# A change to a kernel

A Trainium2 kernel in Tile for eight cores. Each change is traced through the code before it is run; then its result is given, and at the end why.

## The inputs

From the reference program:

~~~python
D_MODEL = 1024
BATCH = 1
SEQ = 512
DEPTH = 2
N_MIXERS = 2
N_A_LAYERS = (DEPTH + 1) // 2
N_B_LAYERS = DEPTH // 2
D_FF = 2816
CHUNK = 128
A_INNER = D_MODEL
A_GROUPS = 8
A_GROUP_DIM = A_INNER // A_GROUPS
B_HEADS = 16
B_HEAD_DIM = D_MODEL // B_HEADS
Q_BLOCK = 128
RMS_EPS = 1e-6
LN_EPS = 1e-5
kernel_name = "hybrid_gmlp_stickbreak_macaron"
_drawn_inputs = setup_float32
def setup_float32(seed: int = 0) -> dict:
    key = jax.random.key(0)
    ks = jax.random.split(key, 16)
    f32 = jnp.float32
    def dense(k, shape, fan_in):
        return jax.random.normal(k, shape, f32) * (fan_in ** -0.5)
    x = jax.random.normal(ks[0], (BATCH, SEQ, D_MODEL), f32)
    norm_pre = 1.0 + 0.05 * jax.random.normal(ks[1], (DEPTH, 3, D_MODEL), f32)
    norm_post = 1.0 + 0.05 * jax.random.normal(ks[2], (DEPTH, 3, D_MODEL), f32)
    ffn_w_gate = dense(ks[3], (DEPTH, 2, D_MODEL, D_FF), D_MODEL)
    ffn_w_up = dense(ks[4], (DEPTH, 2, D_MODEL, D_FF), D_MODEL)
    ffn_w_down = dense(ks[5], (DEPTH, 2, D_FF, D_MODEL), D_FF)
    a_w_in = dense(ks[6], (N_A_LAYERS, D_MODEL, 2 * A_INNER), D_MODEL)
    a_ln_g = 1.0 + 0.05 * jax.random.normal(ks[7], (N_A_LAYERS, A_INNER), f32)
    a_w_s = dense(ks[8], (N_A_LAYERS, A_GROUPS, CHUNK, CHUNK), CHUNK)
    a_b_s = 1.0 + 0.1 * jax.random.normal(ks[9], (N_A_LAYERS, A_GROUPS, CHUNK), f32)
    a_w_out = dense(ks[10], (N_A_LAYERS, A_INNER, D_MODEL), A_INNER)
    b_w_qkv = dense(ks[11], (N_B_LAYERS, D_MODEL, 3 * D_MODEL), D_MODEL)
    b_w_o = dense(ks[12], (N_B_LAYERS, D_MODEL, D_MODEL), D_MODEL)
    return {"x": x, "norm_pre": norm_pre, "norm_post": norm_post,
            "ffn_w_gate": ffn_w_gate, "ffn_w_up": ffn_w_up, "ffn_w_down": ffn_w_down,
            "a_w_in": a_w_in, "a_ln_g": a_ln_g, "a_w_s": a_w_s, "a_b_s": a_b_s,
            "a_w_out": a_w_out, "b_w_qkv": b_w_qkv, "b_w_o": b_w_o}
def setup_float32(seed=0):
    import zlib
    import numpy as np
    out = dict(_drawn_inputs(seed))
    spreads = {}
    factors = {}
    for name, (base, spread) in spreads.items():
        noise = np.random.default_rng([zlib.crc32(name.encode()), seed]).standard_normal(out[name].shape)
        drawn = base * np.exp(spread * noise) if base else spread * noise
        out[name] = __import__('jax').numpy.asarray(drawn.astype(out[name].dtype))
    for name, factor in factors.items():
        out[name] = (out[name] * factor).astype(out[name].dtype)
    return out
def setup_inputs():
    return {k: jnp.asarray(v).astype(jnp.bfloat16) for k, v in setup_float32(0).items()}
~~~

## The kernel

This version passes the check below. Parts that the changes do not touch are left out, as marked.

~~~python
import heapq
from contextlib import ExitStack
import ml_dtypes
import numpy as np
from concourse import bass, mybir
ALL = ("core_a", "core_b", "hbm")
BF = mybir.dt.bfloat16
F32 = mybir.dt.float32
I32 = mybir.dt.int32
ACT = mybir.ActivationFunctionType
ALU = mybir.AluOpType
MAGIC = float(0x5F370000)
B0, B1 = 4.97153618, -3.32579193
KAPPA = 7.0
G8 = [list(range(8))]
def input_shard_spec():
    return {
        "ffn_w_gate": (None, None, None, ALL),
        "ffn_w_up": (None, None, None, ALL),
        "ffn_w_down": (None, None, ALL, None),
        "a_ln_g": (None, ALL),
        "a_w_s": (None, ALL, None, None),
        "a_b_s": (None, ALL, None),
        "a_w_out": (None, ALL, None),
        "b_w_o": (None, ALL, None),
    }
PE, AC, DV, PL = "pe", "ac", "dv", "pl"
LAT = {PE: 200, AC: 165, DV: 130, PL: 130}
DMA_LEAD, DMA_TAIL = 370, 330
ACT_SWITCH = 1283
HEAD_LOADS = 11650.0
# ... lines 32 to 38 stand in the diff
        now = max(now, TUNE.get("first" + group, FIRST[group]))
        for ns in pieces:
            while True:
                hit = [e for s, e in sends if s < now + ns + 150 and e + 50 > now]
                if not hit:
                    break
                now = max(hit) + 60
            out.append(now)
            now += ns + 60
    return out
FIRST = {"G": 12000.0, "F1": 18000.0, "F2": 50000.0, "A": 62000.0, "F3": 80000.0}
def cdve(n):
    return 69 + n / 0.96
def cact(n):
    return 52 + n / 1.2
def cpe(k, n):
    return k * max(27.0, n / 1.94)
class Slot:
    def __init__(self, res):
        self.res, self.idx, self.left, self.readers = res, None, 0, []
class Task:
    __slots__ = ("eng", "dur", "fn", "succ", "ndep", "lat", "acq", "rel", "prio", "ready", "fset", "seq", "end", "start", "name", "dma", "pred", "key")
class Sched:
    def __init__(self, units):
        self.tasks, self.units, self.level, self.key = [], units, 0.0, ""
    def add(self, eng, dur, fn, deps=(), lat=None, acq=(), rel=(), ready=0.0, fset=None, name="", dma=0):
        t = Task()
        t.dma, t.pred = dma, [d for d in deps if d is not None]
        t.eng, t.dur, t.fn, t.lat, t.fset, t.name = eng, dur, fn, LAT[eng] if lat is None else lat, fset, name
        t.acq, t.rel, t.ready, t.succ, t.ndep, t.prio = list(acq), list(rel), ready, [], 0, self.level
        t.key = f"{self.key}.{name}{eng}"
        t.prio = TUNE.get(t.key, t.prio)
# ... lines 71 to 80 left out
    def run(self):
# ... lines 82 to 84 left out
        wait = {e: [] for e in busy}
# ... lines 86 to 97 left out
        while events:
# ... lines 99 to 105 left out
            for e in busy:
# ... lines 107 to 125 left out
                if pick.fset and pick.fset != loaded:
                    dur += ACT_SWITCH
                    loaded = pick.fset
                pick.start, pick.end = now, now + dur
                busy[e] = pick.end
                if pick.dma:
                    load = pick.name == "load"
                    dma_free = max(pick.end + (LOAD_LEAD - 60 if load else DMA_LEAD), dma_free) + pick.dma
                    pick.lat = dma_free + (LOAD_TAIL if load else DMA_TAIL) - pick.end
                    if not load:
# ... lines 136 to 174 left out
class K:
    def __init__(self, tc, ins, outs, es):
# ... lines 177 to 193 left out
        self.turn = [0] * 4
# ... lines 195 to 276 left out
    def ffn_pieces(self, f):
# ... lines 278 to 285 left out
        for i, n in enumerate((128, 128, 96)):
# ... lines 287 to 289 left out
        if self.pacing:
            self.nc.gpsimd.memset(dst[0:1, 0:1, 0:1] if len(dst.shape) == 3 else dst[0:1, 0:1], 0.0)
        e.dma_start(out=dst, in_=src)
    def g_pieces(self, pid):
        ins, wp = self.ins, self.wp
        w = ins["a_w_in"][0]
        half = lambda k0, o, at: lambda e: self.paced(
            e, self.win[:, k0:k0 + 4, o:o + 128], w[k0 * 128:k0 * 128 + 512, bass.ds(pid * 128 + at, 128)].rearrange("(k p) f -> p k f", p=128))
        return [half(k0, o, at) for o, at in ((128, 1024), (0, 0)) for k0 in (0, 4)] + [
            lambda e: self.paced(e, self.wsr[:], ins["a_w_s"][0, 0]),
            lambda e: self.paced(e, self.bsb[:], ins["a_b_s"][0, 0:1, :].broadcast_to([128, 128])),
            lambda e: self.paced(e, self.lng[:], ins["a_ln_g"][0].rearrange("(p o) -> p o", o=1)),
            lambda e: self.paced(e, self.wout[:], ins["a_w_out"][0]),
        ]
    def a_pieces(self, pid):
        ins, wp = self.ins, self.wp
        w = ins["b_w_qkv"][0]
        out = []
        for i in range(3):
            for k0 in (0, 4):
                out.append(lambda e, i=i, k0=k0: self.paced(
                    e, self.wqkv[:, k0:k0 + 4, i * 128:(i + 1) * 128],
                    w[k0 * 128:k0 * 128 + 512, bass.ds(pid * 128 + i * 1024, 128)].rearrange("(k p) f -> p k f", p=128)))
        out.append(lambda e: self.paced(e, self.wo[:], ins["b_w_o"][0]))
        return out
    def xchg(self, c, dst, src, deps, name, **pat):
        return self.xchg_parts(c, [(dst, src, deps)], name, 40 if name[0:2] == "st" else 730, **pat)[0]
    def xchg_parts(self, c, parts, name, dma, **pat):
        sem = self.cc.sems[2 * c + self.turn[c] % 2]
        self.turn[c] += 1
        sent = []
        def go(dst, src):
            sent.append(self.cc.remote_dma_broadcast_einops(dst, src(), remote_sem=sem, **pat))
            if len(sent) == len(parts):
                self.cc.wait_inc(sem, sum(sent), acquire=[dst for dst, _, _ in parts])
        return [self.S.add(PL, 150, lambda dst=dst, src=src: go(dst, src), deps, name=name, dma=dma) for dst, src, deps in parts]
    def idle(self, n):
        def go():
            for _ in range(n):
                self.nc.tensor.matmul(self.banks["u"][0][:, 0:256], self.zero[:, 0:128], self.zero[:], start=True, stop=True)
        return go
    def rsqrt(self, x, p, dep):
        r = self.sb([p, 1], F32, f"r{p}", 8)
        g = self.nc.gpsimd
        return r, self.S.add(PL, 505, lambda: g.tensor_tensor(r()[:], x()[:], self.mhalf[0:p, :], ALU.pow), [dep], name="pow")
    def pick(self, key, default):
        e = TUNE.get(f"{self.S.key}/{key}", default)
        return e, {PE: self.nc.tensor, AC: self.nc.scalar, DV: self.nc.vector, PL: self.nc.gpsimd}[e]
    def copy(self, key, default, n, out, src, deps, rel=(), name=""):
        e, h = self.pick(key, default)
        if e == AC:
            return self.S.add(AC, cact(n), lambda: h.copy(out(), src()), deps, rel=rel, name=name)
        return self.S.add(DV, cdve(n), lambda: h.tensor_copy(out(), src()), deps, rel=rel, name=name)
    def rms(self, src, deps, rel, tag):
        e = self.pick("rms" + tag, DV)[0]
        if e == PL:
            return self.rms_pool(src, deps, rel)
        nc, S, v = self.nc, self.S, self.nc.vector
        sq = self.sb([128, 8, 16], BF, "sq", 4)
# ... lines 349 to 396 left out
    def post(self, c, n, final=False):
# ... lines 398 to 404 left out
        a = S.add(PE, 220, red, [*self.R[c]], acq=[T], name=f"fT{c}")
# ... lines 406 to 409 left out
        e, fh = (DV, v) if held else self.pick("fr", DV)
        b = S.add(e, cdve(128) if e == DV else 411, lambda: fh.tensor_tensor(fg()[:], fg()[:], r(), ALU.mult), [k, b], rel=held, name="fr")
# ... lines 412 to 418 left out
    def pre(self, c, n):
# ... lines 420 to 422 left out
        hg = self.sb([128, 8, 16], F32, "hg", 4)
        e, eh = self.pick("hg", PL)
        b = S.add(e, cdve(128) if e == DV else 411, lambda: eh.tensor_tensor(hg()[:], h[:], self.gT[:, 0, n, :].unsqueeze(2).broadcast_to([128, 8, 16]), ALU.mult), [self.H[c]], name="hg")
        xn = self.sb([128, 8, 16], BF, "xn", 4)
        e, xh = (DV, v) if held else self.pick("xn", DV)
        k = S.add(e, cdve(128) if e == DV else 411, lambda: xh.tensor_tensor(xn()[:], hg()[:], r(), ALU.mult), [k, b], rel=held, name="xn")
        xt = self.xt[c]
        src = lambda: xn()[:].rearrange("p b c -> p (b c)")
        if True:
            self.X[c] = self.xchg(c, xt[:], src, [k], f"ag{c}", repeat="R p (k r) -> S p (k R r)", sizes={"r": 16})
            self.xk[c] = lambda kt: xt[:, kt * 128:(kt + 1) * 128]
        else:
            self.X[c] = self.xchg(c, xt[:], src, [k], f"ag{c}", repeat="R p f -> S p (R f)")
# ... lines 436 to 455 left out
    def head_loads(self):
# ... lines 457 to 462 left out
        for i, k in enumerate(("norm_pre", "norm_post")):
# ... lines 464 to 466 left out
        for i, piece in enumerate(p):
# ... lines 468 to 481 left out
    def paced_loads(self, starts):
# ... lines 483 to 485 left out
        if starts:
            for piece, (key, ns), at in zip(todo, [((g, i), ns) for g, p in LOADS for i, ns in enumerate(p)], starts, strict=True):
                self.loads[key] = S.add(PL, 60, lambda piece=piece: piece(nc.sync), ready=at - LOAD_LEAD, name="load", dma=ns)
    def head_gains(self):
# ... lines 490 to 501 left out
        self.X, self.xk, self.R, self.H, self.kdone = {}, {}, {}, {}, {}
# ... lines 503 to 512 left out
    def head_chunk(self, c):
# ... lines 514 to 526 left out
        for hf in range(2):
            sl = Slot("g")
            def tr(hf=hf, sl=sl):
                ps = self.ps(sl, 512, BF)
                for k in range(4):
                    kt = hf * 4 + k
                    nc.tensor.transpose(ps[:, k * 128:(k + 1) * 128], xs()[:, kt * 128:(kt + 1) * 128], self.ident[:])
            b = S.add(PE, cpe(4, 128), tr, [a], acq=[sl])
            if hf == 0:
# ... lines 536 to 547 left out
    def F(self, f, c, tanh=False, ready=(0,) * 6, after=(), last=False):
# ... lines 549 to 551 left out
        x, g, u = Slot(TUNE.get(f"{S.key}/xbank", "g")), Slot("g"), Slot("u")
# ... lines 553 to 566 left out
        def act(n, p, dst, k, rel, tag, *dep):
# ... lines 568 to 571 left out
            return S.add(AC, cact(n), lambda: nc.scalar.activation(dst()[:], p(), ACT.Silu), [k, *dep, *after], rel=rel, fset="silu", name="silu" + tag)
# ... lines 573 to 581 left out
        for i, ks in enumerate(halves):
# ... lines 583 to 585 left out
        for j in range(2):
            for i, ks in enumerate(halves):
# ... lines 588 to 591 left out
        for i, ks in enumerate(halves):
            a = S.add(PE, cpe(4, 96), mmx(self.wu[f], 96, ks), [a, sxk, *ld(*((6, 7) if i else (4, 5)))], ready=ready[1 + i], name=f"ux{f}{c}")
        b = mul(96, lambda: hx[:, 0:96], lambda: sx()[:], lambda: self.ps(x, 192)[:, 96:192], [a, sxk], [x], "hx")
        tx = Slot(TUNE.get(f"{S.key}/tbank", "s"))
        b = S.add(PE, 66, lambda: nc.tensor.transpose(self.ps(tx, 128, BF), hx[:], self.ident[:]), [b], acq=[tx], name=f"tx{f}{c}")
        ht = self.sb([128, 128], BF, "ht", 2)
        b = self.copy("ht", AC, 128, lambda: ht()[:], lambda: self.ps(tx, 128, BF), [b], [tx], "ht")
        for j in range(2):
            for i, ks in enumerate(halves):
                sl = u2 if j else u
                a = S.add(PE, cpe(4, 128), mms(self.wu[f], sl, j, ks), [a], acq=[sl] if i == 0 and (j == 0 or last) else [], ready=ready[1 + i], name=f"u{f}{c}")
            if j == 0:
                early = a
        hm = self.sb([128, 256], BF, "hm", 4)
        if last:
            e = mul(128, lambda: hm()[:, 0:128], lambda: sg()[:, 0:128], lambda: self.ps(u, 128), [early, s], [u], "hm")
            a = mul(128, lambda: hm()[:, 128:256], lambda: sg()[:, 128:256], lambda: self.ps(u2, 256)[:, 128:256], [a, s], [u2], "hm2")
        else:
            e = a = mul(256, lambda: hm()[:], lambda: sg()[:], lambda: self.ps(u, 256), [a, s], [u], "hm")
        order = (0, 1, 2) if f == 0 else (2, 0, 1)
        mine = lambda j: ht()[:] if j == 2 else hm()[:, j * 128:(j + 1) * 128]
        def down(cols, d):
            return [lambda i=i, j=j: nc.tensor.matmul(self.ps(d, cols.stop - cols.start), mine(j), self.wd[f][:, j, cols], start=i == 0, stop=i == 2) for i, j in enumerate(order)]
        ready = [ready[3 + j] for j in order]
        self.scatter(c, down, cpe(1, 512), [[(e, a, b)[j]] for j in order], last=last, ready=ready, loads=ld(*(8 + j for j in order)))
    def scatter(self, c, mm, cost, deps, ready=(0,) * 3, loads=(None,) * 3, last=False):
        nc, S = self.nc, self.S
        pt = self.sb([128, 1024], BF, f"pt{c}", 1)
        w = 256 if last else 512
        parts, dep = [], None
        for i in range(1024 // w):
            d, cols = Slot("d"), slice(i * w, (i + 1) * w)
            for j, fn in enumerate(mm(cols, d)):
                dep = S.add(PE, cost * w / 512, fn, [loads[j], dep, *deps[j]], acq=[] if j else [d], ready=ready[j], name=f"d{c}")
            e = self.copy(f"pt{i}", AC, w, lambda cols=cols: pt()[:, cols], lambda d=d: self.ps(d, w), [dep], [d], f"pt{i}")
            parts.append((self.recv[c][:, cols], lambda cols=cols: pt()[:, cols], [e]))
        pat = dict(rearrange="R (S r) f -> S (R r) f")
        if last:
            self.R[c] = [self.xchg_parts(c, parts[:3], f"rs{c}", 200, **pat), self.xchg_parts(0, parts[3:], f"rs{c}", 200, **pat)]
        else:
            self.R[c] = self.xchg_parts(c, parts, f"rs{c}", 380, **pat)
    def proj_out(self, c, yT, w, *dep):
        nc = self.nc
        self.scatter(c, lambda cols, d: [lambda: nc.tensor.matmul(self.ps(d, 512), yT()[:], w[:, cols], start=True, stop=True)], cpe(1, 512), [[*dep, self.loads.get(("A", 6) if w is self.wo else ("G", 7))]])
    def table(self, func, fset, after):
        nc = self.nc
        junk = self.sb([1, 1], F32, "tj", 2)
        return self.S.add(AC, 60, lambda: nc.scalar.activation(junk()[:], self.onesf[0:1, 0:1], func), after, fset=fset, name="table")
    def g_setup(self):
        nc, wp, S = self.nc, self.wp, self.S
        sl = Slot("s")
        a = S.add(PE, 80, lambda: nc.tensor.transpose(self.ps(sl, 128, BF), self.wsr[:], self.ident[:]), [self.loads.get(("G", 4))], acq=[sl])
        a = S.add(DV, cdve(128), lambda: nc.vector.tensor_tensor(self.wsT[:], self.ps(sl, 128, BF), self.trilT[:], ALU.mult), [a], rel=[sl])
        self.gset = S.add(DV, 70, lambda: nc.vector.tensor_copy(self.lngf[:], self.lng[:]), [a, self.loads.get(("G", 5)), self.loads.get(("G", 6))])
    def G(self, c, after=()):
        nc, v, S = self.nc, self.nc.vector, self.S
        xk, X = self.xk[c], self.X[c]
        gv, gu = Slot("g"), Slot("u")
        def vmm(ks):
            for kt in ks:
                nc.tensor.matmul(self.ps(gv, 128), xk(kt), self.win[:, kt, 128:256], start=kt == 0, stop=kt == 7)
        def umm(ks):
            for kt in ks:
                nc.tensor.matmul(self.ps(gu, 128), self.win[:, kt, 0:128], xk(kt), start=kt == 0, stop=kt == 7)
        vg = self.sb([128, 128], F32, "vg", 4)
        ug = self.sb([128, 128], F32, "ug", 4)
        st = self.sb([128, 6], F32, "st", 4)
# ... lines 659 to 662 left out
        a = S.add(AC, cact(128), lambda: nc.scalar.activation(vg()[:], self.ps(gv, 128), ACT.Gelu), [a, *after], rel=[gv], fset="gelu", name="gelu")
        a = S.add(DV, cdve(128), lambda: v.bn_stats(st()[:], vg()[:]), [a])
        sta = self.sta[c]
        a = self.xchg(c, sta[:], lambda: st()[:], [a], f"st{c}", repeat="R p f -> S p (R f)")
        b = S.add(PE, cpe(4, 128), lambda: umm(lo), [X, *ld(2)], acq=[gu], name=f"uu{c}")
        b = S.add(PE, cpe(4, 128), lambda: umm(hi), [b, *ld(3)], name=f"uu{c}")
        b = S.add(AC, cact(128), lambda: nc.scalar.activation(ug()[:], self.ps(gu, 128), ACT.Gelu), [b, *after], rel=[gu], fset="gelu", name="gelu")
# ... lines 670 to 679 left out
        a = S.add(PE, 66, lambda: nc.tensor.matmul(self.ps(sl, 128), vn()[:], self.wsT[:], start=True, stop=True), [a, self.gset], acq=[sl], name=f"S{c}")
# ... lines 681 to 698 left out
    def A(self, c):
        nc, v, S = self.nc, self.nc.vector, self.S
        xk, X = self.xk[c], self.X[c]
        bank = [Slot(TUNE.get(f"A{c}/{n}bank", "g")) for n in "qk"] + [Slot(TUNE.get(f"A{c}/vbank", "d"))]
# ... lines 703 to 716 left out
        kd = self.copy("kd", AC, 128, lambda: kT[:, n - 128:n], lambda: self.ps(bank[1], 128), [pk], [bank[1]], "kd")
        q0 = S.add(AC, cact(128), lambda: nc.scalar.activation(qz[0:64, 0, :], self.ps(bank[0], 128)[0:64], ACT.Copy, scale=0.125), [pq], rel=[bank[0]])
        if self.pick("q1", AC)[0] == AC:
            q1 = S.add(AC, cact(128), lambda: nc.scalar.activation(qz[64:128, 1, :], self.ps(bank[0], 128)[64:128], ACT.Copy, scale=0.125), [pq], rel=[bank[0]])
        else:
            q1 = S.add(DV, cdve(128), lambda: v.tensor_scalar(qz[64:128, 1, :], self.ps(bank[0], 128)[64:128], 0.125, None, ALU.mult), [pq], rel=[bank[0]])
        vd = self.copy("vd", AC, 128, lambda: vv[:], lambda: self.ps(bank[2], 128), [pv], [bank[2]], "vd")
        self.kdone[c] = (kd, vd)
        aT = self.sb([128, 2, 512], BF, "aT", 3)
        ad = []
        for h in range(2):
# ... lines 728 to 738 left out
            a = S.add(PE, cpe(1, n) + 66, zmm, [(q0, q1)[h], *[self.kdone[i][0] for i in range(c + 1)]], acq=[z], name=f"z{c}")
# ... lines 740 to 752 left out
        e0 = self.copy("o0", DV, 128, lambda: oT()[0:64, :], lambda: self.ps(o, 256)[0:64, 0:128], [a], [o], "oT")
        e1 = self.copy("o1", DV, 128, lambda: oT()[64:128, :], lambda: self.ps(o, 256)[64:128, 128:256], [a], [o], "oT")
        self.proj_out(c, oT, self.wo, e0, e1)
    def final_setup(self):
# ... lines 757 to 764 left out
        def load():
            for cb in range(8):
                nc.sync.dma_start(out=self.g4[16 * cb:16 * cb + 16, :], in_=self.ins["norm_post"][1, 2:3, cb * 128:(cb + 1) * 128].broadcast_to([16, 128]))
        S.add(PL, 0, load, ready=92000)
        S.add(DV, 135, lambda: nc.vector.tensor_scalar(self.g4f[:], self.g4[:], 0.5, None, ALU.mult), ready=100000)
    def rows_res(self, c):
# ... lines 771 to 773 left out
        a = S.add(PE, 280, lambda: nc.tensor.matmul(self.ps(sl, 128), h[:].rearrange("p k r -> p (k r)"), self.identf[:], start=True, stop=True), [self.H[c]], acq=[sl], name="hr")
# ... lines 775 to 777 left out
    def final_cols(self, c):
        nc, v, S = self.nc, self.nc.vector, self.S
        hb, k = self.post(c, 5, final=True)
        T = Slot("t")
        o = self.sb([128, 128], BF, "rows", 3)
        k = S.add(PE, 66, lambda: nc.tensor.transpose(self.ps(T, 128, BF), hb()[:].rearrange("p k r -> p (k r)"), self.ident[:]), [k], acq=[T], name="ft")
        a = self.copy("ft", AC, 128, lambda: o()[:], lambda: self.ps(T, 128, BF), [k], [T], "ft")
        fin = self.xt[c]
        a = self.xchg(c, fin[:], lambda: o()[:], [a], f"fin{c}", repeat="R (c r) f -> S (R r) (c f)", sizes={"r": 16})
        S.add(PL, 0, lambda: nc.sync.dma_start(out=self.out[0, c * 128:(c + 1) * 128, :], in_=fin[:]), [a], lat=2000)
    def final_rows(self, c):
        nc, v, S = self.nc, self.nc.vector, self.S
        recv = self.recv[c]
        T = Slot("t")
        def red(cbs):
            for cb in cbs:
                nc.tensor.matmul(self.ps(T, 128), self.seld[:, cb, :], recv[:, cb * 128:(cb + 1) * 128], start=cb == 0, stop=cb == 7)
        a = S.add(PE, 6 * 66, lambda: red(range(6)), self.R[c][0], acq=[T], name=f"fT{c}")
        a = S.add(PE, 2 * 66, lambda: red(range(6, 8)), [a, *self.R[c][1]], name=f"fT{c}")
        junk = self.sb([128, 128], BF, "fj", 1)
        part = self.sb([128, 1], F32, "fp", 1)
        k = S.add(AC, cact(128) + 93, lambda: nc.scalar.activation(junk()[:], self.ps(T, 128), ACT.Square, accum_out=part()[:]), [a], rel=[T])
        fg = self.sb([128, 128], F32, "fgr", 1)
        b = S.add(DV, cdve(128), lambda: v.tensor_tensor(fg()[:], self.ps(T, 128), self.g4f[:], ALU.mult), [a], rel=[T])
        sl = Slot("s")
        k = S.add(PE, 110, lambda: nc.tensor.matmul(self.ps(sl, 1), self.mod16[:], part()[:], start=True, stop=True), [k], acq=[sl], name="fs")
        ms = self.sb([128, 1], F32, "fms", 1)
        k = S.add(DV, 69, lambda: v.tensor_scalar(ms()[:], self.ps(sl, 1), 1e-6, None, ALU.add), [k], rel=[sl])
        r, k = self.rsqrt(ms, 128, k)
        o = self.sb([128, 128], BF, "fo", 1)
        k = S.add(DV, cdve(128), lambda: v.scalar_tensor_tensor(o()[:], fg()[:], r()[:, 0:1], self.h4[:], ALU.mult, ALU.add), [k, b, self.HR[c]])
        fin = self.xt[c]
        for hf, (e, ch) in enumerate(((nc.sync, c), (nc.scalar, 1))):
            cols = slice(hf * 512, (hf + 1) * 512)
            (a,) = self.xchg_parts(ch, [(fin[:, cols], lambda hf=hf: o()[hf * 64:(hf + 1) * 64, :], [k])], f"fin{c}", 380, repeat="R (c r) f -> S (R r) (c f)", sizes={"r": 16})
            S.add(PL if hf == 0 else AC, 0, lambda e=e, cols=cols: e.dma_start(out=self.out[0, c * 128:(c + 1) * 128, cols], in_=fin[:, cols]), [a], lat=2000)
def build(k, starts):
    C = range(4)
    S = k.S = Sched({r: len(b) for r, b in k.banks.items()})
    k.turn = [0] * 4
    k.ndiag = 0
    def at(level, key, fn, *a, **kw):
        S.level, S.key = level + TUNE.get("@" + key, 0.0), key
        return fn(*a, **kw)
    NORM, MIX = 2000, 1000
    at(5000, "table0", k.table, ACT.Silu, "silu", [])
    at(2999.5, "head", k.head_gains)
    for c in C:
        at(3000 - c, f"head{c}", k.head_chunk, c)
    at(2990, "rows", k.head_rows)
    at(3000, "load", k.paced_loads, starts)
    at(2980, "gset", k.g_setup)
    at(3500, "pad", k.pads)
    gel = []
    def F(f, c, **kw):
        at(-10 * f - c, f"F{f}{c}", k.F, f, c, **kw)
    for c in C:
        F(0, c, tanh=c == 3, ready=(5400, 6500, 8380, 9170, 9970, 10570))
        last_silu = k.silu if c < 3 else last_silu
        at(NORM - c, f"N0{c}", k.N, c, 0)
    tg = at(4000, "table1", k.table, ACT.Gelu, "gelu", [last_silu])
    for c in C:
        at(MIX - c, f"G{c}", k.G, c, after=[tg])
        gel.append(k.gelu)
        at(NORM - c, f"N1{c}", k.N, c, 1)
    ts = at(4000, "table2", k.table, ACT.Silu, "silu", gel)
    for c in C:
        F(1, c, tanh=c == 0, after=[ts] if c else ())
        at(NORM - c, f"N2{c}", k.N, c, 2)
    for c in C:
        F(2, c)
        at(NORM - c, f"N3{c}", k.N, c, 3)
    for c in C:
        at(MIX - c, f"A{c}", k.A, c)
        at(NORM - c, f"N4{c}", k.N, c, 4)
    k.HR = {}
    at(0, "fset", k.final_setup)
    for c in C:
        F(3, c, last=c == 3)
        if c == 3:
            at(-100, "hr", k.rows_res, c)
        at(NORM - c, f"N5{c}", k.final_rows if c == 3 else k.final_cols, c)
def kernel(tc, ins, outs):
    with ExitStack() as es:
        k = K(tc, ins, outs, es)
        nc = tc.nc
        k.head_loads()
        k.a_setup()
        k.tiles()
        shared = [t[:] for t in (*k.xt, *k.recv, *k.sta)]
        with tc.collective(replica_groups=G8, shared_outs=shared, sems=8) as cc:
            k.cc = cc
            build(k, None)
            k.S.run()
            build(k, place_loads(k.S.sends))
            k.S.run()
            k.S.fill(k.idle, "u")
            E = mybir.EngineType
            with tc.manual_schedule(engines={E.PE, E.Activation, E.DVE, E.Pool, E.SP}):
                k.consts()
                k.consts2()
                k.late_consts()
                k.a_fill()
                k.S.emit()
~~~

## The check

Each version is built for the chip and then run in the instruction-level simulator with its race detector on. The run must end, and the outputs must be finite and agree with the reference within bounds. A version can fail by a data race, a semaphore race, a deadlock, NaN or inf, wrong values, a read of memory that it has not written, or a refusal by the build. The simulator fills memory that was never written with NaN and refuses most reads of bytes that still belong to an earlier tile. Tile gives a tile its slot at its first write; tiles of one tag take their slots in the order in which the code first writes them, while other ready work may be reordered; a deadlock over slots is found when the kernel is built.

## Change 1, to the kernel above

~~~diff
--- before.py
+++ after.py
@@ -32,7 +32,778 @@
 LOAD_LEAD, LOAD_TAIL = 1160, 920
 _FFN = [560] * 8 + [800, 800, 600]
 LOADS = [("G", [740] * 4 + [190, 190, 60, 800]), ("F1", _FFN), ("F2", _FFN), ("A", [740] * 6 + [800]), ("F3", _FFN)]
-TUNE = {}
+TUNE = {
+    "A0.aT0pe": 20607.46,
+    "A0.aTdv": 11896.07,
+    "A0.ac": 13221.88,
+    "A0.d0pe": -28009.02,
+    "A0.dv": 3720.27,
+    "A0.k0pe": -6283.49,
+    "A0.kddv": 19872.77,
+    "A0.keepac": -23229.55,
+    "A0.o0pe": -1063.26,
+    "A0.oTdv": -11034.62,
+    "A0.pt0ac": 7269.19,
+    "A0.pt1ac": 13063.99,
+    "A0.q0pe": 15109.94,
+    "A0.rs0pl": -951.79,
+    "A0.subdv": -23226.74,
+    "A0.subpl": 719.88,
+    "A0.thac": 20085.67,
+    "A0.v0pe": 10538.79,
+    "A0.vddv": 22629.69,
+    "A0.z0pe": 20308.92,
+    "A0/aT0": "dv",
+    "A0/aT1": "dv",
+    "A0/kd": "dv",
+    "A0/qbank": "d",
+    "A0/sub1": "pl",
+    "A0/vd": "dv",
+    "A1.aT1pe": -13363.7,
+    "A1.aTac": -7889.27,
+    "A1.ac": -21136.04,
+    "A1.d1pe": -8518.91,
+    "A1.dv": -20024.29,
+    "A1.k1pe": -13087.15,
+    "A1.kdac": 8663.25,
+    "A1.keepac": -20929.46,
+    "A1.o1pe": 33557.4,
+    "A1.oTac": -20383.37,
+    "A1.oTdv": 2330.9,
+    "A1.pt0ac": -9374.56,
+    "A1.pt1ac": -3325.59,
+    "A1.q1pe": -3059.13,
+    "A1.rs1pl": -16172.67,
+    "A1.subdv": -5447.17,
+    "A1.thac": 21510.23,
+    "A1.v1pe": -27480.16,
+    "A1.vdac": -21966.11,
+    "A1.z1pe": 9204.2,
+    "A1/kbank": "g",
+    "A1/o0": "ac",
+    "A1/q1": "ac",
+    "A1/qbank": "s",
+    "A2.aT2pe": 23477.28,
+    "A2.aTac": 23619.59,
+    "A2.ac": 5079.31,
+    "A2.d2pe": -8187.26,
+    "A2.dv": -15249.95,
+    "A2.k2pe": -86.9,
+    "A2.kdac": 10479.09,
+    "A2.keepac": -1168.29,
+    "A2.o2pe": 15095.43,
+    "A2.oTac": 27562.4,
+    "A2.oTdv": 35695.92,
+    "A2.pt0ac": 19763.93,
+    "A2.pt1ac": 22923.84,
+    "A2.q2pe": 13964.5,
+    "A2.rs2pl": 16800.21,
+    "A2.subdv": 13396.77,
+    "A2.subpl": 3441.17,
+    "A2.thac": -30709.67,
+    "A2.v2pe": 5078.81,
+    "A2.vdac": -25589.94,
+    "A2.z2pe": -10806.54,
+    "A2/kbank": "g",
+    "A2/o1": "ac",
+    "A2/qbank": "u",
+    "A2/sub0": "pl",
+    "A2/vbank": "u",
+    "A2/vd": "ac",
+    "A3.aT3pe": -18372.76,
+    "A3.aTac": 139.73,
+    "A3.aTdv": 3216.52,
+    "A3.ac": -14773.1,
+    "A3.d3pe": 3305.23,
+    "A3.dv": -21650.6,
+    "A3.k3pe": 25126.51,
+    "A3.kdac": 18344.4,
+    "A3.keepac": -24989.13,
+    "A3.o3pe": -10932.44,
+    "A3.oTac": 14084.1,
+    "A3.oTdv": 6307.99,
+    "A3.pt0ac": 18173.86,
+    "A3.pt1dv": -27553.63,
+    "A3.q3pe": 9050.57,
+    "A3.rs3pl": 6304.43,
+    "A3.subdv": 8841.6,
+    "A3.subpl": -3737.85,
+    "A3.thac": -1945.39,
+    "A3.v3pe": 81.49,
+    "A3.vddv": 8179.74,
+    "A3.z3pe": -20556.77,
+    "A3/aT1": "dv",
+    "A3/kbank": "d",
+    "A3/o1": "ac",
+    "A3/pt0": "ac",
+    "A3/pt1": "dv",
+    "A3/q1": "ac",
+    "A3/qbank": "g",
+    "A3/sub0": "pl",
+    "A3/vbank": "g",
+    "A3/vd": "dv",
+    "F00.d0pe": -11595.7,
+    "F00.g00pe": -33789.27,
+    "F00.gx00pe": 24604.6,
+    "F00.hmdv": -21612.5,
+    "F00.htac": 11117.43,
+    "F00.hxdv": -6758.65,
+    "F00.pt0ac": -7376.84,
+    "F00.pt1ac": 8047.35,
+    "F00.rs0pl": -9248.23,
+    "F00.siluac": 4357.6,
+    "F00.siluxac": -8072.5,
+    "F00.tx00pe": -1603.32,
+    "F00.u00pe": -1155.27,
+    "F00.ux00pe": -4690.39,
+    "F00/tbank": "s",
+    "F00/xbank": "g",
+    "F01.d1pe": -14986.61,
+    "F01.g01pe": 17625.39,
+    "F01.gx01pe": -17456.57,
+    "F01.hmdv": 11228.94,
+    "F01.htac": 8994.96,
+    "F01.hxdv": 1854.2,
+    "F01.pt0ac": -13639.68,
+    "F01.pt1ac": -8316.04,
+    "F01.rs1pl": -22033.51,
+    "F01.siluac": 20375.68,
+    "F01.siluxac": 17900.41,
+    "F01.tx01pe": 12912.23,
+    "F01.u01pe": -21659.8,
+    "F01.ux01pe": 1499.62,
+    "F02.d2pe": 23610.05,
+    "F02.g02pe": 23537.98,
+    "F02.gx02pe": -14997.99,
+    "F02.hmdv": 878.25,
+    "F02.htac": -20112.77,
+    "F02.hxdv": 17472.94,
+    "F02.pt0ac": -14429.56,
+    "F02.pt1ac": 8500.8,
+    "F02.rs2pl": -3751.88,
+    "F02.siluac": 5210.78,
+    "F02.siluxac": -2593.95,
+    "F02.tx02pe": -14918.36,
+    "F02.u02pe": 8679.56,
+    "F02.ux02pe": 20300.12,
+    "F03.d3pe": -21553.96,
+    "F03.g03pe": -14918.75,
+    "F03.gx03pe": -32433.19,
+    "F03.hmdv": -33753.63,
+    "F03.htac": -8075.59,
+    "F03.hxdv": -28919.3,
+    "F03.pt0ac": 5371.37,
+    "F03.pt1ac": 15052.08,
+    "F03.rs3pl": 3067.99,
+    "F03.tadv": -26464.8,
+    "F03.tanhac": -1605.26,
+    "F03.tanhxac": -9072.12,
+    "F03.taxdv": -29509.72,
+    "F03.tx03pe": -16306.41,
+    "F03.u03pe": -15310.39,
+    "F03.ux03pe": -6418.13,
+    "F10.d0pe": -27635.95,
+    "F10.g10pe": 6200.03,
+    "F10.gx10pe": -20054.34,
+    "F10.hmdv": 9792.0,
+    "F10.htac": -14479.94,
+    "F10.hxdv": -2008.3,
+    "F10.pt0ac": -6585.25,
+    "F10.pt1ac": 13091.51,
+    "F10.rs0pl": -11595.2,
+    "F10.tadv": 19850.42,
+    "F10.tanhac": -13025.95,
+    "F10.tanhxac": 8866.25,
+    "F10.taxdv": -3743.07,
+    "F10.tx10pe": -14087.92,
+    "F10.u10pe": -30832.56,
+    "F10.ux10pe": -2156.51,
+    "F10/tbank": "d",
+    "F10/xbank": "g",
+    "F11.d1pe": 10994.16,
+    "F11.g11pe": -23348.17,
+    "F11.gx11pe": 6856.46,
+    "F11.hmdv": -33788.94,
+    "F11.htac": 18220.62,
+    "F11.hxdv": -14479.08,
+    "F11.pt0ac": 31933.49,
+    "F11.pt1ac": -23215.88,
+    "F11.rs1pl": 17993.09,
+    "F11.siluac": -28784.28,
+    "F11.siluxac": -14592.13,
+    "F11.tx11pe": 11367.06,
+    "F11.u11pe": 5613.0,
+    "F11.ux11pe": -13370.46,
+    "F11/tbank": "d",
+    "F12.d2pe": -3047.2,
+    "F12.g12pe": -15455.63,
+    "F12.gx12pe": -6036.44,
+    "F12.hmdv": 15726.23,
+    "F12.htdv": 8887.32,
+    "F12.hxdv": 21010.73,
+    "F12.pt0ac": -30037.28,
+    "F12.pt1ac": -20597.57,
+    "F12.rs2pl": -21359.57,
+    "F12.siluac": -4576.72,
+    "F12.siluxac": -28242.7,
+    "F12.tx12pe": -7928.08,
+    "F12.u12pe": -8728.34,
+    "F12.ux12pe": -2293.8,
+    "F12/ht": "dv",
+    "F12/tbank": "s",
+    "F13.d3pe": -18310.82,
+    "F13.g13pe": -19775.88,
+    "F13.gx13pe": -18872.56,
+    "F13.hmdv": -5578.83,
+    "F13.htac": 5407.65,
+    "F13.hxdv": -5570.29,
+    "F13.pt0ac": 12855.83,
+    "F13.pt1ac": 9918.71,
+    "F13.rs3pl": 5294.12,
+    "F13.siluac": 3860.13,
+    "F13.siluxac": -4325.01,
+    "F13.tx13pe": 19498.77,
+    "F13.u13pe": -14372.69,
+    "F13.ux13pe": 3739.24,
+    "F13/tbank": "t",
+    "F20.d0pe": 972.35,
+    "F20.g20pe": -23395.65,
+    "F20.gx20pe": 2171.92,
+    "F20.hmdv": 13079.79,
+    "F20.htdv": -4690.89,
+    "F20.hxdv": -29508.78,
+    "F20.pt0ac": 20359.5,
+    "F20.pt1dv": -16265.86,
+    "F20.rs0pl": -1309.9,
+    "F20.siluac": 10111.13,
+    "F20.siluxac": 15108.68,
+    "F20.tx20pe": 70.82,
+    "F20.u20pe": -3214.65,
+    "F20.ux20pe": -12219.4,
+    "F20/ht": "dv",
+    "F20/pt1": "dv",
+    "F20/tbank": "t",
+    "F21.d1pe": -2478.72,
+    "F21.g21pe": -6919.67,
+    "F21.gx21pe": 29809.73,
+    "F21.hmdv": -2869.27,
+    "F21.htac": -22284.11,
+    "F21.hxdv": -14216.51,
+    "F21.pt0dv": -28531.27,
+    "F21.pt1ac": -7957.35,
+    "F21.rs1pl": -29179.07,
+    "F21.siluac": -7963.11,
+    "F21.siluxac": -26553.69,
+    "F21.tx21pe": 10504.95,
+    "F21.u21pe": 15006.68,
+    "F21.ux21pe": 17660.5,
+    "F21/pt0": "dv",
+    "F21/tbank": "d",
+    "F22.d2pe": -874.12,
+    "F22.g22pe": -5694.21,
+    "F22.gx22pe": 8376.99,
+    "F22.hmdv": 164.99,
+    "F22.htac": -14189.24,
+    "F22.hxdv": 13750.81,
+    "F22.pt0ac": -6276.34,
+    "F22.pt1ac": 13092.23,
+    "F22.rs2pl": 23541.9,
+    "F22.siluac": -33532.53,
+    "F22.siluxac": 7250.9,
+    "F22.tx22pe": 12800.99,
+    "F22.u22pe": 9116.58,
+    "F22.ux22pe": 7251.4,
+    "F23.d3pe": -12279.77,
+    "F23.g23pe": -1184.98,
+    "F23.gx23pe": -14031.97,
+    "F23.hmdv": -22538.41,
+    "F23.htac": 396.28,
+    "F23.hxdv": 9468.07,
+    "F23.pt0ac": -2297.17,
+    "F23.pt1ac": -31613.02,
+    "F23.rs3pl": -17101.35,
+    "F23.siluac": 23355.02,
+    "F23.siluxac": 22370.45,
+    "F23.tx23pe": -25429.09,
+    "F23.u23pe": -18176.06,
+    "F23.ux23pe": -1156.6,
+    "F23/tbank": "d",
+    "F23/xbank": "d",
+    "F30.d0pe": -11614.23,
+    "F30.g30pe": 6324.56,
+    "F30.gx30pe": 9688.91,
+    "F30.hmdv": 8711.6,
+    "F30.htac": 2220.15,
+    "F30.hxdv": -13984.64,
+    "F30.pt0ac": 3430.61,
+    "F30.pt1ac": 18418.12,
+    "F30.rs0pl": 23647.83,
+    "F30.siluac": 31875.92,
+    "F30.siluxac": 3785.09,
+    "F30.tx30pe": 13126.89,
+    "F30.u30pe": 11174.49,
+    "F30.ux30pe": -16716.91,
+    "F30/tbank": "t",
+    "F30/xbank": "t",
+    "F31.d1pe": 1175.22,
+    "F31.g31pe": -23283.13,
+    "F31.gx31pe": -24414.1,
+    "F31.hmdv": -25796.68,
+    "F31.htac": 17526.67,
+    "F31.hxdv": 19350.88,
+    "F31.pt0ac": -29742.22,
+    "F31.pt1ac": 2167.93,
+    "F31.rs1pl": 21761.99,
+    "F31.siluac": -1106.8,
+    "F31.siluxac": 14865.27,
+    "F31.tx31pe": 10512.52,
+    "F31.u31pe": 8976.87,
+    "F31.ux31pe": -3568.28,
+    "F31/xbank": "s",
+    "F32.d2pe": 11528.11,
+    "F32.g32pe": -5251.86,
+    "F32.gx32pe": -16222.3,
+    "F32.hmdv": -3665.04,
+    "F32.htac": 7777.67,
+    "F32.hxdv": 9452.44,
+    "F32.pt0ac": 164.49,
+    "F32.pt1dv": 14805.55,
+    "F32.rs2pl": -16305.91,
+    "F32.siluac": 22412.64,
+    "F32.siluxac": -10185.0,
+    "F32.tx32pe": 8699.7,
+    "F32.u32pe": 8449.16,
+    "F32.ux32pe": 8021.44,
+    "F32/pt0": "ac",
+    "F32/pt1": "dv",
+    "F32/xbank": "s",
+    "F33.d3pe": 9669.75,
+    "F33.g33pe": 14519.95,
+    "F33.gx33pe": 4178.84,
+    "F33.hm2dv": -9709.46,
+    "F33.hmdv": 11302.63,
+    "F33.htac": -20042.74,
+    "F33.hxdv": 22413.14,
+    "F33.pt0ac": 1895.33,
+    "F33.pt1ac": -18675.86,
+    "F33.pt2ac": 5973.55,
+    "F33.pt3ac": 14163.54,
+    "F33.rs3pl": -18588.04,
+    "F33.siluac": 15182.2,
+    "F33.siluxac": 29552.42,
+    "F33.tx33pe": 37053.97,
+    "F33.u33pe": 23344.91,
+    "F33.ux33pe": 19095.9,
+    "G0.S0pe": 10073.21,
+    "G0.d0pe": -27605.85,
+    "G0.dv": -5375.31,
+    "G0.geluac": 2927.25,
+    "G0.powpl": -10186.16,
+    "G0.pt0ac": 11468.01,
+    "G0.pt1ac": 13818.0,
+    "G0.rs0pl": -9450.98,
+    "G0.st0pl": -7175.66,
+    "G0.uu0pe": -22651.3,
+    "G0.v0pe": -10796.59,
+    "G1.S1pe": -3442.97,
+    "G1.d1pe": -23228.94,
+    "G1.dv": -5446.34,
+    "G1.geluac": 11481.37,
+    "G1.powpl": -15302.75,
+    "G1.pt0ac": 8681.04,
+    "G1.pt1ac": 1074.52,
+    "G1.rs1pl": 21225.86,
+    "G1.st1pl": -23665.14,
+    "G1.uu1pe": -21644.71,
+    "G1.v1pe": 6486.76,
+    "G2.S2pe": -15460.97,
+    "G2.d2pe": -2560.01,
+    "G2.dv": 14274.09,
+    "G2.geluac": -25576.82,
+    "G2.powpl": -2498.01,
+    "G2.pt0ac": -14937.94,
+    "G2.pt1ac": 15208.75,
+    "G2.rs2pl": -7268.34,
+    "G2.st2pl": 8159.5,
+    "G2.uu2pe": -1520.94,
+    "G2.v2pe": -5086.58,
+    "G3.S3pe": 10564.58,
+    "G3.d3pe": -28170.45,
+    "G3.dv": 6316.2,
+    "G3.geluac": -19888.45,
+    "G3.powpl": 22011.02,
+    "G3.pt0ac": 5444.37,
+    "G3.pt1ac": -23868.17,
+    "G3.rs3pl": 6219.01,
+    "G3.st3pl": -8739.89,
+    "G3.uu3pe": -8237.84,
+    "G3.v3pe": 9265.38,
+    "N00.ag0pl": 12765.54,
+    "N00.fT0pe": -6445.78,
+    "N00.fgdv": 19299.16,
+    "N00.frdv": 6374.93,
+    "N00.hdv": 31344.24,
+    "N00.hgdv": 17277.7,
+    "N00.npostdv": 15120.97,
+    "N00.npredv": 5834.43,
+    "N00.sqpostac": -3440.75,
+    "N00.sqpreac": -1900.6,
+    "N00.sspostpe": 5403.15,
+    "N00.ssprepe": 18042.97,
+    "N00.xndv": -8426.38,
+    "N00/hg": "dv",
+    "N01.ag1pl": 12484.11,
+    "N01.fT1pe": -11407.81,
+    "N01.fgdv": 2646.27,
+    "N01.frdv": -25503.45,
+    "N01.hdv": -27888.45,
+    "N01.hgpl": 297.73,
+    "N01.npostdv": 352.1,
+    "N01.npredv": -1165.23,
+    "N01.sqpostac": 11866.73,
+    "N01.sqpreac": -15163.46,
+    "N01.sspostpe": 9589.36,
+    "N01.ssprepe": 2472.63,
+    "N01.xndv": 9769.57,
+    "N02.ag2pl": 5214.31,
+    "N02.fT2pe": -13679.82,
+    "N02.fgdv": -13618.37,
+    "N02.frdv": 1224.81,
+    "N02.hdv": 10041.89,
+    "N02.hgpl": 18162.95,
+    "N02.npostdv": -3543.12,
+    "N02.npredv": -15408.89,
+    "N02.sqpostac": -12747.21,
+    "N02.sqpreac": 12791.71,
+    "N02.sspostpe": 1748.95,
+    "N02.ssprepe": -344.11,
+    "N02.xndv": -16110.36,
+    "N03.ag3pl": -23642.66,
+    "N03.fT3pe": -28806.81,
+    "N03.fgdv": 7441.19,
+    "N03.frdv": 13245.98,
+    "N03.hdv": 12791.71,
+    "N03.hgpl": -14148.34,
+    "N03.npostdv": -16475.86,
+    "N03.npredv": 23397.44,
+    "N03.sqpostac": 19532.81,
+    "N03.sqpreac": 16985.82,
+    "N03.sspostpe": 7256.85,
+    "N03.ssprepe": -30709.17,
+    "N03.xndv": 16972.2,
+    "N10.ag0pl": -10075.84,
+    "N10.fT0pe": 14162.65,
+    "N10.fgdv": -9754.11,
+    "N10.frdv": -8599.53,
+    "N10.hdv": -4732.59,
+    "N10.hgdv": 5216.96,
+    "N10.npostdv": 15738.82,
+    "N10.npredv": 5343.12,
+    "N10.sqpostac": -14720.14,
+    "N10.sqpreac": 15243.01,
+    "N10.sspostpe": -25047.48,
+    "N10.ssprepe": -10445.19,
+    "N10.xndv": -25777.03,
+    "N10/hg": "dv",
+    "N11.ag1pl": 2110.72,
+    "N11.fT1pe": 25957.1,
+    "N11.fgdv": 1799.58,
+    "N11.frdv": 15235.49,
+    "N11.hgpl": 16126.74,
+    "N11.hpl": -11213.7,
+    "N11.npostdv": 4779.21,
+    "N11.npredv": -13337.17,
+    "N11.sqpostac": 2241.22,
+    "N11.sqpreac": -26092.24,
+    "N11.sspostpe": 18253.31,
+    "N11.ssprepe": 8210.1,
+    "N11.xnpl": -13025.45,
+    "N11/h": "pl",
+    "N11/xn": "pl",
+    "N12.ag2pl": -15338.03,
+    "N12.fT2pe": 1612.1,
+    "N12.fgdv": -8906.23,
+    "N12.frdv": -24574.1,
+    "N12.hdv": -8325.61,
+    "N12.hgpl": 11274.15,
+    "N12.npostdv": 14196.36,
+    "N12.npredv": 12375.07,
+    "N12.sqpostac": 5380.35,
+    "N12.sqpreac": 8831.21,
+    "N12.sspostpe": -14328.78,
+    "N12.ssprepe": 11292.24,
+    "N12.xndv": -12294.44,
+    "N13.ag3pl": 13977.95,
+    "N13.fT3pe": -2812.71,
+    "N13.fgdv": -7681.27,
+    "N13.frpl": -5974.66,
+    "N13.hdv": -20113.98,
+    "N13.hgdv": 2537.86,
+    "N13.npostdv": -21659.78,
+    "N13.npredv": -8735.6,
+    "N13.sqpostac": -11606.22,
+    "N13.sqpreac": 9107.06,
+    "N13.sspostpe": 17358.32,
+    "N13.ssprepe": -300.41,
+    "N13.xndv": 1897.1,
+    "N13/fr": "pl",
+    "N13/hg": "dv",
+    "N20.ag0pl": -17070.71,
+    "N20.fT0pe": -16459.89,
+    "N20.fgdv": -21460.67,
+    "N20.frpl": -2103.19,
+    "N20.hdv": 6227.86,
+    "N20.hgpl": 5462.83,
+    "N20.npostdv": 11915.99,
+    "N20.npredv": 18184.73,
+    "N20.sqpostac": -16522.51,
+    "N20.sqpreac": 21414.95,
+    "N20.sspostpe": -10181.27,
+    "N20.ssprepe": 922.47,
+    "N20.xndv": 149.26,
+    "N20/fr": "pl",
+    "N21.ag1pl": -12439.01,
+    "N21.fT1pe": 1266.4,
+    "N21.fgdv": 395.78,
+    "N21.frpl": -25562.75,
+    "N21.hgdv": 14864.87,
+    "N21.hpl": -373.69,
+    "N21.npostdv": 8487.01,
+    "N21.npredv": -18387.6,
+    "N21.sqpostac": 9608.53,
+    "N21.sqpreac": -5086.08,
+    "N21.sspostpe": -8316.22,
+    "N21.ssprepe": -11030.7,
+    "N21.xnpl": -10023.9,
+    "N21/fr": "pl",
+    "N21/h": "pl",
+    "N21/hg": "dv",
+    "N21/xn": "pl",
+    "N22.ag2pl": -16222.8,
+    "N22.fT2pe": -18130.7,
+    "N22.fgdv": 5566.62,
+    "N22.frpl": 1800.3,
+    "N22.hdv": 20547.32,
+    "N22.hgpl": -21061.96,
+    "N22.npostdv": -30742.11,
+    "N22.npredv": -12230.75,
+    "N22.sqpostac": 20883.52,
+    "N22.sqpreac": -10108.37,
+    "N22.sspostpe": 8507.47,
+    "N22.ssprepe": 9131.32,
+    "N22.xnpl": -11595.7,
+    "N22/fr": "pl",
+    "N22/xn": "pl",
+    "N23.ag3pl": -30113.84,
+    "N23.fT3pe": -3040.83,
+    "N23.fgdv": 14734.92,
+    "N23.frdv": 9481.64,
+    "N23.hgdv": 4504.34,
+    "N23.hpl": 1906.32,
+    "N23.npostdv": 20646.55,
+    "N23.npredv": -677.36,
+    "N23.sqpostac": -1352.59,
+    "N23.sqpreac": 15805.44,
+    "N23.sspostpe": 15004.69,
+    "N23.ssprepe": 15877.91,
+    "N23.xndv": 8218.49,
+    "N23/h": "pl",
+    "N23/hg": "dv",
+    "N30.ag0pl": 14972.61,
+    "N30.fT0pe": 3160.08,
+    "N30.fgdv": 4765.11,
+    "N30.frdv": -4658.91,
+    "N30.hdv": -3515.27,
+    "N30.hgpl": -11053.86,
+    "N30.npostdv": -18600.04,
+    "N30.npredv": 7990.99,
+    "N30.sqpostac": 11581.07,
+    "N30.sqpreac": 16916.66,
+    "N30.sspostpe": 5639.81,
+    "N30.ssprepe": 17010.51,
+    "N30.xnpl": 9880.39,
+    "N30/xn": "pl",
+    "N31.ag1pl": -15965.45,
+    "N31.fT1pe": 17468.9,
+    "N31.fgdv": -1637.08,
+    "N31.frdv": 4089.77,
+    "N31.hdv": -21913.4,
+    "N31.hgpl": -10478.91,
+    "N31.npostdv": 8759.82,
+    "N31.npredv": 16537.47,
+    "N31.sqpostac": -9935.17,
+    "N31.sqpreac": 17292.35,
+    "N31.sspostpe": 19591.75,
+    "N31.ssprepe": 815.42,
+    "N31.xndv": -14083.69,
+    "N32.ag2pl": 4502.85,
+    "N32.fT2pe": -76.87,
+    "N32.fgdv": 30494.3,
+    "N32.frdv": -23168.86,
+    "N32.hdv": -14565.14,
+    "N32.hgpl": 29848.76,
+    "N32.npostdv": -70.46,
+    "N32.npredv": -14513.42,
+    "N32.sqpostac": 12912.99,
+    "N32.sqpreac": 8391.41,
+    "N32.sspostpe": -4383.44,
+    "N32.ssprepe": -4513.21,
+    "N32.xndv": 11009.51,
+    "N33.ag3pl": 17054.99,
+    "N33.fT3pe": -9186.76,
+    "N33.fgdv": 21973.87,
+    "N33.frdv": 22707.16,
+    "N33.hdv": -11339.59,
+    "N33.hgpl": 4014.37,
+    "N33.npostdv": 3567.58,
+    "N33.npredv": -15014.27,
+    "N33.sqpostac": 381.88,
+    "N33.sqpreac": 20546.82,
+    "N33.sspostpe": 4665.56,
+    "N33.ssprepe": 5472.87,
+    "N33.xndv": 4034.73,
+    "N40.ag0pl": 16418.89,
+    "N40.fT0pe": 9438.22,
+    "N40.fgdv": -11583.99,
+    "N40.frdv": -15799.34,
+    "N40.hdv": 12641.85,
+    "N40.hgpl": -5252.11,
+    "N40.npostdv": 8361.87,
+    "N40.npredv": 20172.53,
+    "N40.sqpostac": -290.54,
+    "N40.sqpreac": -15982.32,
+    "N40.sspostpe": 299.55,
+    "N40.ssprepe": 3510.8,
+    "N40.xndv": -17777.81,
+    "N40/xn": "dv",
+    "N41.ag1pl": 764.15,
+    "N41.fT1pe": 5377.62,
+    "N41.fgdv": 8049.91,
+    "N41.frdv": 17010.01,
+    "N41.hdv": -18320.81,
+    "N41.hgdv": 7467.67,
+    "N41.npostdv": -16679.39,
+    "N41.npredv": 16243.45,
+    "N41.sqpostac": 31352.44,
+    "N41.sqpreac": 7664.43,
+    "N41.sspostpe": -8313.66,
+    "N41.ssprepe": 16961.24,
+    "N41.xndv": -27042.18,
+    "N41/hg": "dv",
+    "N41/rmspost": "pe",
+    "N42.ag2pl": -17163.75,
+    "N42.fT2pe": 13944.26,
+    "N42.fgdv": -23577.31,
+    "N42.frdv": 11311.52,
+    "N42.hdv": 6302.49,
+    "N42.hgpl": -14099.42,
+    "N42.npostdv": 6303.57,
+    "N42.npredv": 10179.72,
+    "N42.sqpostac": 6094.58,
+    "N42.sqpreac": -4122.77,
+    "N42.sspostpe": 29555.42,
+    "N42.ssprepe": 6028.31,
+    "N42.xndv": -1290.54,
+    "N42/hg": "pl",
+    "N43.ag3pl": -13094.01,
+    "N43.fT3pe": 18526.11,
+    "N43.fgdv": 801.15,
+    "N43.frdv": 5455.49,
+    "N43.hdv": 8105.05,
+    "N43.hgpl": -10556.24,
+    "N43.npostdv": -25282.67,
+    "N43.npredv": -4855.23,
+    "N43.sqpostac": -1216.55,
+    "N43.sqpreac": 22568.7,
+    "N43.sspostpe": 13971.84,
+    "N43.ssprepe": 10099.69,
+    "N43.xnpl": 13430.78,
+    "N43/xn": "pl",
+    "N50.dv": 8038.29,
+    "N50.fT0pe": -19497.91,
+    "N50.fgdv": 22256.57,
+    "N50.fin0pl": -296.89,
+    "N50.frdv": 9957.88,
+    "N50.ftac": 6461.05,
+    "N50.ftpe": 11343.83,
+    "N50.npostdv": 5204.15,
+    "N50.pl": 9552.56,
+    "N50.sqpostac": -9687.16,
+    "N50.sspostpe": 13221.16,
+    "N50/fr": "dv",
+    "N51.dv": -6875.62,
+    "N51.fT1pe": -7532.65,
+    "N51.fgdv": -8978.16,
+    "N51.fin1pl": -6628.93,
+    "N51.frpl": 10844.73,
+    "N51.ftac": -1651.75,
+    "N51.ftpe": -773.66,
+    "N51.npostdv": -3401.65,
+    "N51.pl": 20623.16,
+    "N51.sqpostac": 19070.97,
+    "N51.sspostpe": -28107.21,
+    "N51/fr": "pl",
+    "N52.dv": -23535.84,
+    "N52.fT2pe": -21189.57,
+    "N52.fgdv": 6618.45,
+    "N52.fin2pl": -3736.26,
+    "N52.frpl": 14520.45,
+    "N52.ftac": -10660.5,
+    "N52.ftpe": 32004.97,
+    "N52.npostdv": -33471.4,
+    "N52.pl": 15956.58,
+    "N52.sqpostac": 6635.62,
+    "N52.sspostpe": -20557.27,
+    "N52/fr": "pl",
+    "N52/rmspost": "dv",
+    "N53.ac": 9883.78,
+    "N53.dv": -1824.12,
+    "N53.fT3pe": 10178.31,
+    "N53.fin3pl": -802.71,
+    "N53.fspe": -5176.01,
+    "N53.pl": 5130.05,
+    "N53.powpl": -7016.47,
+    "firstA": 52189,
+    "firstF1": 10590,
+    "firstF2": 54590,
+    "firstF3": 82283,
+    "firstG": 12396,
+    "fset.dv": 9752.46,
+    "fset.pl": 7917.61,
+    "gset.dv": 1894.83,
+    "gset.pe": -9430.17,
+    "head.dv": 17632.96,
+    "head.pe": -20415.72,
+    "head0.ac": -12684.04,
+    "head0.dv": -15493.9,
+    "head0.pe": 10608.66,
+    "head0.pl": -9099.39,
+    "head0.powpl": 352.6,
+    "head1.ac": -5494.85,
+    "head1.dv": 397.28,
+    "head1.pe": 5952.0,
+    "head1.pl": 746.85,
+    "head1.powpl": -15326.01,
+    "head2.ac": 13409.91,
+    "head2.dv": 13098.21,
+    "head2.pe": 32368.71,
+    "head2.pl": 10289.49,
+    "head2.powpl": 23011.9,
+    "head3.ac": 10807.95,
+    "head3.dv": 9074.62,
+    "head3.pe": -16004.84,
+    "head3.pl": -15711.71,
+    "head3.powpl": -14938.44,
+    "hr.ac": 10743.61,
+    "hr.hrpe": -18864.06,
+    "load.loadpl": 2170.02,
+    "pad.pl": 18231.0,
+    "rows.dv": 26495.07,
+    "rows.pe": -901.29,
+    "table0.tableac": -24240.46,
+    "table1.tableac": -3379.53,
+    "table2.tableac": 442.05,
+}
 def place_loads(sends):
     out, now, sends = [], 0.0, sorted(sends)
     for group, pieces in LOADS:
~~~

### Trace

1. The diff has one hunk. `TUNE = {}` becomes a dict with four kinds of entry.
 - Dotted keys (`"F00.d0pe"`) replace a task's `prio`, so they alter the issue order on PE, AC, DV and PL.
 - Slash keys ending in `bank` (`A0/qbank`, `F10/tbank`, `F23/xbank`) alter the PSUM bank class of a `Slot`.
 - Other slash keys (`N11/xn`, `A0/kd`, `N13/fr`, `A0/sub1`, `N41/rmspost`) alter the engine.
 - `first*` keys alter the start times in `place_loads`.
 No shape, tile, semaphore index or transfer is edited.

2. Priorities. `t.prio = TUNE.get(t.key, t.prio)` touches only the heap order, while `succ` and `ndep` still come from `deps`. Can a number as low as -33789 (`F00.g00pe`) make a consumer issue before its producer? A task becomes eligible through its dependencies, so a priority ranks ready tasks only. Several tasks share a key (both halves of `g00`, both `gelu` of a chunk), but they are chained or independent and a tie breaks no dependency. Lines 71 to 80 and the core of `run` are left out. On the printed lines, data order is kept.

3. Engine picks against PSUM. The Trainium skill's PSUM page states that GpSimd cannot touch PSUM, so each `"pl"` needs SBUF operands.
 - `hg` multiplies `h[:]` by `gT`, neither of them a PSUM view. The new values are `dv` and, at N42, the default `pl`.
 - `xn` (N11, N21, N22, N30, N43) multiplies `hg()` by `r()`. Could `r()` sit in PSUM? The line `e, xh = (DV, v) if held else self.pick("xn", DV)` forces DV whenever a bank is held.
 - `fr` (N13, N20, N21, N22, N51, N52) has the same guard, and `fg` is an `sb` tile.
 - `h` and `sub` on Pool sit in left-out lines and cannot be read.
 - For the copies, `self.copy` has only AC and DV branches, and the values given (`kd`, `vd`, `aT0`, `aT1`, `o0`, `o1`, `pt0`, `pt1`, `ht`) are all `ac` or `dv`. Both engines read PSUM and write SBUF.
 - `A1/q1` and `A3/q1` are `ac`, which is the printed default branch.

4. `N41/rmspost` is `"pe"`. Does `pick` fail on it? Its dict has a `PE` entry, so it returns. `rms` then compares `e == PL`, which is false, and goes on into left-out lines. If that path holds a bank, the `held` guard covers `fr`, and `N41.frdv` agrees with a DV choice there.

5. Bank classes and widths. The x slot uses `self.ps(x, 192)`, which is 192 x 4 = 768 bytes. A tbank uses 128 bf16, 256 bytes. The q, k and v slots use 128 fp32, 512 bytes. The classes in use elsewhere hold `ps(d, 512)` for "d" and `ps(T, 128)` for "t". Does 768 bytes fit "t" (`F30/xbank`) and "s" (`F31`, `F32`)? A PSUM bank is 2 KiB. The line giving each class its tile size is left out; if each unit is one bank, 768 fits. `Slot.readers` and the `rel` lists free a bank after its readers, as with the default class.

6. Bank-wait cycles. In A0, q takes "d", v defaults to "d" and k takes "g". `proj_out` later takes "d" for two `pt` parts. q is released by q0 and q1, and v by `vd`, all on AC or DV and waiting only on the projection. In A3, q and v take "g" and k takes "d"; they also release through copies. In F23, x takes "d" and tbank "d": x is released by `hx`, before `tx` acquires, and `tx` is released by `ht`, before the down matmuls need it. In F30, x takes "t" and tbank "t", in the same order. F33 keeps x, g, u and a later `u2` at their defaults. No bank-wait cycle appears within one chunk.

7. Starts. G: max(0, 12396) = 12396. Its pieces sum to 740 x 4 + 190 + 190 + 60 + 800 = 4200, plus 8 x 60 = 480, so it ends at about 17076 before collision shifts. F1: max(17076, 10590) = 17076, against 18000 before. F2: 54590. Its pieces sum to 4480 + 2200 = 6680, plus 11 x 60 = 660, so about 61930. A: max(61930, 52189) = 61930. The list keeps one entry per piece, 8 + 11 + 11 + 7 + 11 = 48, so `strict=True` holds. Each load's first reader carries `self.loads` as a dependency, so a shifted start delays the reader and never lets it read early.

8. Exchange semaphores. `sem = self.cc.sems[2 * c + self.turn[c] % 2]` is chosen when tasks are added, so priorities do not change the assignment. Turn t + 2 reuses turn t's semaphore. Can a peer's t + 2 increment arrive before this core met wait t? In an ordinary chain, `ag` follows the reduced `rs`, and the next `rs` reads the gathered `xt`. A core sending t + 2 has received t + 1 from every core, and each sent that only after consuming t. Data closes this whatever the priorities.

9. The borrowed turns are the exception: `xchg_parts(0, parts[3:], ...)` in F33 and `ch = 1` in `final_rows`. Channel 0 carries rs0 of F30, fin0, then the last rs3 part, which reuses rs0's semaphore. No data edge ties fin0 to rs3, so does the new order turn them round? `N50.fin0pl` is -296.89 and `F33.rs3pl` is -18588.04, so Pool prefers fin0 when both are ready. F30 starts three chunks before F33's send, and chunk 3 still needs its gate, up, down and `pt3`.

10. Could PE starve chunk 0's `fT0` (-19497.91) behind F33's matmuls (`u33pe` 23344.91, `d3pe` 9669.75)? F33 stalls on silu, `hx`, `tx`, `ht` and `hm`, and a ready `fT0` fills such a gap. Channel 1 carries rs1, fin1, then half of fin3. `fin1pl` is -6628.93 against `fin3pl` -802.71, but fin3 needs rs3 received from all, then Square, `fs` and `powpl`, so fin1 is far ahead in time. The order rests on the modelled schedule rather than on a data edge.

11. SBUF rotation. "ht" has 2 buffers and "aT" has 3. Would a third `ht` be written before the first one's readers? For F0, `tx02` (-14918) ranks below `d0` (-11595.7), so d0 goes first once ready. The other phases cannot be settled without the left-out run loop.

12. Weighing. The edit changes order, engines and bank classes, and each printed operand is legal where it lands. The riskiest new access is the reuse of channel 0's semaphore by the last rs3 part under the new order. It is closed by fin0 outranking rs3 on Pool and by chunk 3's own longer chain. Residual risk lies in that reuse and in buffer rotation. The forecast is a pass.

Verdict before the run: it passes the check (chance of passing: 73 in 100).

### Result

The version failed with a semaphore race.

~~~text
concourse.bass_interp.WorkerRaceCondition: Worker process crashed during simulation: 1 (exit code 1), 2 (exit code 1), 4 (exit code 1), 5 (exit code 1), 6 (exit code 1), 7 (exit code 1), 8 (exit code 1)
Worker 1 raised bass_rust.SemaphoreRace: core 5 (I-3178) increments semaphore 102:collective_1_88 from 176 to 178 and is ordered neither after PE (I-5231)'s wait for it >= 176 nor after core 0 (I-2782) (incremented it to 146), core 0 (I-2810) (incremented it to 148), core 4 (I-2782) (incremented it to 150), core 5 (I-2782) (incremented it to 152), core 1 (I-2782) (incremented it to 154), core 3 (I-2782) (incremented it to 156), core 7 (I-2782) (incremented it to 158), core 3 (I-2810) (incremented it to 160), core 7 (I-2810) (incremented it to 162), core 6 (I-2782) (incremented it to 164), core [cut]
(The other workers' errors are in this exception's `raised`, and on stderr.)
~~~

## Trying a fix

Core 5's I-3178 adds to semaphore 102 while a PE waits for 176. A channel's odd turns give 16 + 32 + 32 + 32 + 32 = 144; F3's two-part rs (I-2782, I-2810) makes 176, awaited by fT. Turn 13 exists only where channels are borrowed: channel 0 by `self.xchg_parts(0, parts[3:], ...)`, channel 1 by `(nc.scalar, 1)`. Likely channel 0: a core sends rs3's last part on its own pt3, ordered after no peer's fT0 wait. Steps 9 and 10 weighed Pool order and time, which order no peer. The retuned priorities, `"N50.fT0pe": -19497.91` among them, likely removed the ordering that the old issue order gave by chance. Either borrower needs a semaphore without an earlier wait; two fresh ones leave the tuned order intact.

~~~diff
--- before.py
+++ after.py
@@ -1399,5 +1399,5 @@
         pat = dict(rearrange="R (S r) f -> S (R r) f")
         if last:
-            self.R[c] = [self.xchg_parts(c, parts[:3], f"rs{c}", 200, **pat), self.xchg_parts(0, parts[3:], f"rs{c}", 200, **pat)]
+            self.R[c] = [self.xchg_parts(c, parts[:3], f"rs{c}", 200, **pat), self.xchg_parts(4, parts[3:], f"rs{c}", 200, **pat)]
         else:
             self.R[c] = self.xchg_parts(c, parts, f"rs{c}", 380, **pat)
@@ -1579,5 +1579,5 @@
         k = S.add(DV, cdve(128), lambda: v.scalar_tensor_tensor(o()[:], fg()[:], r()[:, 0:1], self.h4[:], ALU.mult, ALU.add), [k, b, self.HR[c]])
         fin = self.xt[c]
-        for hf, (e, ch) in enumerate(((nc.sync, c), (nc.scalar, 1))):
+        for hf, (e, ch) in enumerate(((nc.sync, c), (nc.scalar, 4))):
             cols = slice(hf * 512, (hf + 1) * 512)
             (a,) = self.xchg_parts(ch, [(fin[:, cols], lambda hf=hf: o()[hf * 64:(hf + 1) * 64, :], [k])], f"fin{c}", 380, repeat="R (c r) f -> S (R r) (c f)", sizes={"r": 16})
@@ -1586,5 +1586,5 @@
     C = range(4)
     S = k.S = Sched({r: len(b) for r, b in k.banks.items()})
-    k.turn = [0] * 4
+    k.turn = [0] * 5
     k.ndiag = 0
     def at(level, key, fn, *a, **kw):
@@ -1637,5 +1637,5 @@
         k.tiles()
         shared = [t[:] for t in (*k.xt, *k.recv, *k.sta)]
-        with tc.collective(replica_groups=G8, shared_outs=shared, sems=8) as cc:
+        with tc.collective(replica_groups=G8, shared_outs=shared, sems=10) as cc:
             k.cc = cc
             build(k, None)
~~~

Channel 4 is used twice: turn 0 takes sems[8] for rs3's last part, turn 1 takes sems[9] for half of fin3. Neither has an earlier wait to race with, and channels 0 and 1 end at turn 12, ordered by their data. The collective asks for 10 semaphores instead of 8, which the build could refuse. Buffer rotation and left-out Pool operands under the new order may still hide a second fault; a pass is more likely. Chance of passing: 80 in 100.

The patched version passed the check.

The pass confirms that the borrowed transfers caused the reported race and that ten semaphores build; the version was not run on a chip. The patch cures the fault for the check, keeps every tuned value and gives up two semaphores. No run separates channel 0's hunk from channel 1's. "ordered after no peer's fT0 wait" says too much: the message names one PE's wait. "needs a semaphore without an earlier wait" does too: a message chain would also serve.

## Why change 1 failed

The detector's rule decides: a remote increment that is ordered neither after the wait nor after the increments which that wait counts is reported, whether it lands before or after the wait. In this kernel, which has no barrier between the cores, only a chain of messages between the cores orders a peer's increment, and no printed dependency ties chunk 0's `fT0` wait to the rs3 part on channel 0, or chunk 1's `fT1` wait to the half of fin3 on channel 1. Before the change the default levels put N5 (2000 - c) above F3, which likely placed that PE wait ahead of a later send of the same core; the core of `run` is left out, so the issue order before and after the change is not shown.

On a chip. By the code nothing excludes that the increment of the rs3 part lands before the counted ones of rs0 and lets the wait pass early; whether that happens on a chip depends on the timing (not run).

The trace in hindsight. Steps 9, 10 and 12 went wrong. Step 9 found the place, "reuses rs0's semaphore", but then asked whether fin0 or rs3 goes first on Pool. fin0 is on the even semaphore, so that question does not matter. Step 10 made the same slip on channel 1, where it compared fin3 with fin1 although fin3's half reuses rs1's semaphore. Step 10 admitted that the order "rests on the modelled schedule rather than on a data edge", yet step 12 called it closed by Pool priority and a longer chain.

Step 8's own rule would have pointed to it: the sender has received something that each peer sent after consuming the old round. Core 5's chunk 3 rs needs the peers' `ag3`, which has no data dependence on chunk 0's `fT0`. Step 10's "a ready `fT0` fills such a gap" was an assumption about one core's queue, and would give no order between cores by itself. The patched version no longer rests on either question, because the two transfers share no semaphore with rs0 or rs1.

To carry over. When a change reorders a kernel whose exchanges share semaphores between chunks, count each semaphore's turns and find, for every reuse, a message chain to the new send, either from the old wait on each receiver or from all the increments which that wait counts; local priority and elapsed time do not supply one.
